# A change to a kernel

A Trainium2 kernel in raw Bass. Each change is traced through the code before it is run; then its result is given, and at the end why.

## The inputs

From the reference program:

~~~python
D_MODEL = 1024
BATCH = 1
SEQ = 512
DEPTH = 1
N_META = 16
BLOCK = 128
META_PAD = BLOCK - N_META
HEAD_DIM = 64
SB_HEADS = (D_MODEL // 2) // HEAD_DIM
RWKV_HEADS = (D_MODEL // 2) // HEAD_DIM
SB_WIDTH = SB_HEADS * HEAD_DIM
RWKV_WIDTH = RWKV_HEADS * HEAD_DIM
MIX_WIDTH = SB_WIDTH + RWKV_WIDTH
D_FF = 2816
W_LORA = 32
A_LORA = 32
G_LORA = 96
N_RWKV_COLS = 3 * RWKV_WIDTH + W_LORA + A_LORA + G_LORA
IN_COLS = 3 * SB_WIDTH + N_RWKV_COLS
RMS_EPS = 1e-6
LNX_EPS = 64e-5
GRID_W = 64
A_HEADS = 4
B_HEADS = 8
NA_ROWS_MAX = 8
NA_COLS = 16
C_HEADS = 8
C_KV_HEADS = 2
WINDOW = 128
T5_BUCKETS = 32
T5_MAX_DIST = 128
N_BRANCH = 3
BRANCH_W = 512
A_COLS = 3 * A_HEADS * 2 * HEAD_DIM
B_COLS = 3 * B_HEADS * HEAD_DIM
C_COLS = (C_HEADS + 2 * C_KV_HEADS) * HEAD_DIM
IN_COLS_2 = A_COLS + B_COLS + C_COLS
EPS = 1e-6
NEG = -1e30
_drawn_inputs = setup_inputs
def setup_inputs(seed=0):
    out = dict(first_inputs(seed))
    for name, value in second_inputs(seed + 1).items():
        if name != "x":
            out[name + "_2"] = value
    return out
def setup_inputs(seed=0):
    import zlib
    import numpy as np
    out = dict(_drawn_inputs(seed))
    spreads = {}
    factors = {'ffn1_norm': 4.651,
     'mix_norm': 2.909,
     'rwkv_w_up': 3.522,
     'rwkv_k_k': 20.167,
     'rwkv_k_a': 2.77,
     'rwkv_lnx_w': 21.291,
     'rwkv_lnx_b': 21.362,
     'ffn2_norm': 6.824,
     'lambda_q2_2': 4.614,
     'lambda_k2_2': 175.288,
     'subln_gain_2': 2.885,
     'sink_logits_2': 66.333,
     'norm_ffn2_2': 3.049}
    for name, (base, spread) in spreads.items():
        noise = np.random.default_rng([zlib.crc32(name.encode()), seed]).standard_normal(out[name].shape)
        drawn = base * np.exp(spread * noise) if base else spread * noise
        out[name] = __import__('jax').numpy.asarray(drawn.astype(out[name].dtype))
    for name, factor in factors.items():
        out[name] = (out[name] * factor).astype(out[name].dtype)
    return out
~~~

## The kernel

This version passes the check below. Parts that the changes do not touch are left out, as marked.

~~~python
import itertools
import math
from contextlib import ExitStack
import numpy as np
import concourse.bass as bass
from concourse import mybir
F32 = mybir.dt.float32
F32R = mybir.dt.float32r
ALU = mybir.AluOpType
ACT = mybir.ActivationFunctionType
AX = mybir.AxisListType
D = 1024
DT = D // 128
# ... lines 14 to 40 left out
NREL = L + SEQ - 1
# ... lines 42 to 45 left out
    at = 0
    for name, n in [("ffn1_norm", 8), ("mix_norm", 8), ("ffn2_norm", 8), ("final_norm", 8),
                    ("mu", 12), ("mu_wa", 1), ("mu_g", 1), ("w0", 4), ("a0", 4), ("k_k", 4),
                    ("k_a", 4), ("r_k", 4), ("lnx_w", 4), ("lnx_b", 4), ("norm_ffn1_2", 8),
                    ("norm_mix_2", 8), ("norm_ffn2_2", 8), ("final_norm_2", 8), ("subln", 1),
                    ("lq1", 1), ("lk1", 1), ("lq2", 1), ("lk2", 1)]:
        VECS[name] = at
        at += n
    return at
NVEC = _vec_columns()
LEVELS = [2, 4, 8, 16, 32]
CONSTS = {name: 128 * i for i, name in enumerate(
    ["ident", "ones", "pair_ones", "sb_mask", "head_of", "of_head_0", "of_head_1", "of_head_2", "of_head_3", "center"])}
C_CHUNK = 128 * len(CONSTS)
CHUNK = {name: C_CHUNK + 64 * i for i, name in enumerate(
    ["neg_strict", "incl", "strict", "incl_again", "first_t", "first_u", "ident", "ident_again"]
    + [f"level_{b}" for b in LEVELS])}
C_RESET = C_CHUNK + 64 * len(CHUNK)
NCONST = C_RESET + L
def shape_constants():
    c = np.zeros((128, NCONST), np.float32)
    p, f = np.arange(128)[:, None], np.arange(128)[None, :]
    def put(name, m):
        c[:, CONSTS[name]:CONSTS[name] + 128] = m
    put("ident", p == f)
    put("ones", 1)
    put("pair_ones", p // CH == f // CH)
    put("center", (p == f) - (p // CH == f // CH) / CH)
    put("head_of", f % 32 == 2 * (f // 32) + p // CH)
    for i in range(4):
        put(f"of_head_{i}", p % 32 == 2 * i + f // CH)
    put("sb_mask", np.where(f == 127, -NEG, np.where(f < p, 0.0, NEG)))
    def put_chunk(name, m):
        c[:, CHUNK[name]:CHUNK[name] + CH] = m
    s, t = p % CH, np.arange(CH)[None, :]
    put_chunk("neg_strict", np.where(s < t, -1.0, 0.0))
    put_chunk("strict", s < t)
    for name in ("incl", "incl_again"):
        put_chunk(name, s <= t)
    put_chunk("first_t", np.where((s // 2 == t // 2) & (s % 2 == 1) & (t % 2 == 0), -1.0, 0.0))
    put_chunk("first_u", np.where((s // 2 == t // 2) & (s % 2 == 0) & (t % 2 == 1), -1.0, 0.0))
    for name in ("ident", "ident_again"):
        put_chunk(name, s == t)
    for b in LEVELS:
        put_chunk(f"level_{b}", (s // (2 * b) == t // (2 * b)) & (s // b % 2 == 0) & (t // b % 2 == 1))
    reset = np.ones(L, np.float32)
    reset[0] = 0
    reset[NM::CH] = 0
    c[:, C_RESET:C_RESET + L] = reset
    return c
def bucket_onehot():
    rel = 511 - np.arange(NREL)
    n = np.abs(rel)
    nf = np.maximum(n, 1).astype(np.float32)
    large = 8 + (np.log(nf / np.float32(8)) / np.float32(math.log(16)) * np.float32(8)).astype(np.int32)
    bucket = np.where(rel > 0, 16, 0) + np.where(n < 8, n, np.minimum(large, 15))
    onehot = (np.arange(32)[:, None] == bucket[None]).astype(np.float32)
# ... lines 103 to 114 stand in the diff
    steps += [("part", 2, 0), ("p", last, 7), ("p", last, 3), ("p", last, 4), ("part", 2, 1)]
    return steps + [("down", 2, m) for m in range(DT)]
STEPS_OF_FFN = ffn_steps()
def ffn_ring(f):
    def downs(c):
        return [[("down", f, c, m)] for m in range(DT)]
    ring = [[("ab", f, 0)], [("c", f, 0), ("d", f, 0)], [("ab", f, 1)]]
    for n in range(FT - 1):
        ring += [[("e", f, n), ("c", f, n + 1)], [("g", f, n), ("d", f, n + 1)], [("f", f, n)]]
        if n + 1 in BEFORE_DOWN:
            ring += downs(BEFORE_DOWN[n + 1])
        if n + 2 < FT:
            ring.append([("ab", f, n + 2)])
    last = downs(2)
    return ring + [[("e", f, FT - 1), ("g", f, FT - 1)]] + last[:1] + [[("f", f, FT - 1)]] + last[1:]
def t3_made(f, i):
    return 1 if f == 0 else 4 * f - 3 + i + 1
class Weights:
    def __init__(self, dram):
        stages = [("ffn", 0), [(name, i) for name, i in PROJECTIONS], [("w_out", m) for m in range(DT)], ("ffn", 1), ("ffn", 2)]
        second = []
        for name, n in (("a_q", 4), ("a_k", 4), ("a_v", 4), ("b_q", 4), ("b_k", 4), ("b_v", 4),
                        ("c_q", 4), ("c_v", 1), ("c_k", 2)):
            second += [(name, i) for i in range(n)]
        gates = []
        for m in range(DT):
            for b in BRANCHES:
                gates += [("w_gate_2", b * DT + m), ("w_branch_2", b * DT + m)]
        stages += [second, gates + [("w_out_2", m) for m in range(DT)], ("ffn", 3)]
        self.done, ring, steps = {}, [], 0
        for stage in stages:
            if stage[0] == "ffn":
                f = stage[1]
                ring += ffn_ring(f)
                for kind, x, y in STEPS_OF_FFN:
                    if kind == "p" or kind == "down":
                        steps += 1
                        self.done[kind, f, x, y] = steps
            else:
                ring += [[unit] for unit in stage]
                for unit in stage:
                    steps += 1
                    self.done[unit] = steps
        self.items, self.at, self.half, self.freed = [], {}, [], []
        pairs, last = [], 0
        for held in ring:
            for x, item in enumerate(held):
                self.at[item] = len(self.items)
                self.items.append(item)
                value = 0
                if item[0] == "f":
                    self.half.append((NSPLIT, None))
                    value, last = last, self.done["p", item[1], item[2], 4]
                else:
                    self.half.append((len(pairs) % NSPLIT, x if len(held) == 2 else None))
# ... lines 170 to 172 left out
                self.freed.append(max(value, self.freed[-1] if self.freed else 0))
            if held[0][0] != "f":
                pairs.append(held)
        self.order_loads(dram)
    def ends_of(self, held):
        step = {"c": 5, "d": 6, "e": 7, "g": 3}
# ... lines 179 to 184 left out
    def order_loads(self, dram):
# ... lines 186 to 188 left out
        def load(key, view, slot, rank, until):
            filled[slot] += 1
            self.loads.append((key, view))
# ... lines 192 to 220 left out
SEMAPHORES = (
# ... lines 222 to 224 left out
    + ["w_hi", "w_lo", "w_used",
       "n_hi", "n_lo", "sq", "acc", "rsum", "root", "inv", "spread", "rt",
# ... lines 227 to 256 left out
    at = {}
    for i, (name, _) in enumerate(takes):
        at[name] = (i % slots, takes[i - slots][1] if i >= slots else ("load", 0))
    return at
def pairs_in_turn(takes, released, first=0):
    at = {}
    for i, (name, end) in enumerate(takes):
        pair = (first + i) % 4
        at[name] = (pair, (released[2 * pair], released[2 * pair + 1]))
# ... lines 266 to 291 left out
    for u, step in mixer_order(units, "PE"):
# ... lines 293 to 302 left out
    for u, step in mixer_order(units, "ACT"):
# ... lines 304 to 317 left out
    for u, step in mixer_order(units, "DVE"):
# ... lines 319 to 341 left out
def build(nc, dram, out):
    ctx = ExitStack()
    with ctx:
# ... lines 345 to 357 left out
        X, at = place("X", 0, DT, L)
        WR, at = place("WR", at, NR, SLOT)
        WH, at = place("WH", at, NSPLIT, SLOT, dtype=F32R)
        WL, at = place("WL", at, NSPLIT, SLOT, dtype=F32R)
        CST, at = place("CST", at, NCONST)
        VEC, at = place("VEC", at, NVEC)
        RT, at = place("RT", at, L)
        TMP, at = place("TMP", at, 4, L)
        SM, at = place("SM", at, 64)
        ENDS, at = place("ENDS", at, 4, 1 + SEQ // CH)
# ... lines 368 to 370 left out
        NHI, at = place("NHI", at, DT, L, dtype=F32R)
        NLO, at = place("NLO", at, DT, L, dtype=F32R)
# ... lines 373 to 375 left out
        OPH, at = place("OPH", AT_N, 6, 4, HALF, dtype=F32R)
        OPL, at = place("OPL", at, 6, 4, HALF, dtype=F32R)
        HH_A, at = place("HH_A", at, HS // 2, L, dtype=F32R)
        FILLER, _ = place("FILLER", at, 512)
        HL_A, at = place("HL_A", at, HS // 2, L, dtype=F32R)
        T4H, at = place("T4H", at, 4, HALF, dtype=F32R)
        WH_LAST, at = place("WH_LAST", at, 512, dtype=F32R)
        WL_LAST, at = place("WL_LAST", at, 512, dtype=F32R)
        assert at <= FREE + 16 * L + 5 * SEQ
        HH_B, at = place("HH_B", FREE + 16 * L + 5 * SEQ, HS // 2, L, dtype=F32R)
        HL_B, at = place("HL_B", at, HS // 2, L, dtype=F32R)
        TMPU, at = place("TMPU", at, 2, L)
        META, at = place("META", at, 2, DT, NM)
        FOLD, at = place("FOLD", at, 24)
        T14, at = place("T14", FREE + 22 * L + 10 * SEQ, 4, HALF)
        G12, at = place("G12", at, 2, HALF)
        T2F, at = place("T2F", at, 4, HALF)
        T3F, at = place("T3F", at, 4, HALF)
        WR_MORE, _ = place("WR_MORE", at - 8 * HALF, NX, SLOT)
        SUMS, at = place("SUMS", at, 4, 512)
        T4L, at = place("T4L", at, 4, HALF, dtype=F32R)
        NEGS, at = place("NEGS", at, 4, 8)
        assert at <= total_cols // 8 * 8 - 2 * L
        PS = ctx.enter_context(nc.psum_tensor("PS", [128, 8, 512], F32))
        bias_rows = nc.dram_tensor("bias_rows", [2, 12, NREL], F32).ap()
        KEEP = FREE + DT * L
        Y_S, at = place("Y_S", FREE - 192, 4, L)
        AT_KAPPA = at
        assert AT_KAPPA + 4 * LP == KEEP
        QK, at = place("QK", KEEP, 8, L)
# ... lines 406 to 412 left out
        WA, at = place("WA", AT_RKV + 12 * LP, L)
# ... lines 414 to 419 left out
        LORA, at = place("LORA", AT_END, 2, 512)
        KROOT, at = place("KROOT", at, HALF)
        assert at <= total_cols
        T_EVEN, at = place("T_EVEN", FREE, 3, L)
        assert at <= AT_KAPPA
        T_LAST, at = place("T_LAST", at_t, L)
        assert at <= AFTER_BONUS
        WORK = [(T_EVEN[:, 0, :], T_EVEN[:, 1, :], T_EVEN[:, 2, :]), (TMP[:, 2, :], TMP[:, 3, :], T_LAST)]
        KEEPS, at = place("KEEPS", AT_N, 4, 1344)
        PROD, at = place("PROD", at, 1344)
        assert at <= FREE - 192
        RENEW, at = place("RENEW", AT_END, 1344)
        assert at <= total_cols
        TURNED = [TMP.rearrange("p a n -> p (a n)")[:, 0:1792], AFTER]
        LORA_G, at = place("LORA_G", AT_END, 512)
        SMALL_1, at = place("SMALL_1", at, 768)
        assert at <= total_cols
        chunk_homes, chunk_turned = [], []
        flat_tmp = TMP.rearrange("p a n -> p (a n)")
        def chunk_home(s, at, small):
# ... lines 440 to 446 left out
            chunk_homes.append((NB, XC, TU, *rest))
            chunk_turned.append(BCV)
            return at
        at = chunk_home(0, AT_N, None)
        at = chunk_home(1, at, SMALL_1)
        at = chunk_home(2, at, flat_tmp[:, 0:768])
        assert at <= FREE - 192
        at = chunk_home(3, KEEP, flat_tmp[:, 768:1536])
        RS, SA = (flat_tmp[:, 1536 + 256 * i:1792 + 256 * i].rearrange("p (a n) -> p a n", a=4) for i in range(2))
        ST, at = place("ST", at, 2, 4, HD)
        STT, at = place("STT", at, 4, HD)
        BCV4, at = place("BCV4", at, 3, 4, HD)
        chunk_turned.append(BCV4)
        Y_R, _ = place("Y_R", AT_RKV - 4 * L, 4, L)
        assert at <= AT_RKV - 4 * L
        CEN, at = place("CEN", AFTER_BONUS, 4, L)
        HROOT, at = place("HROOT", at, 128)
# ... lines 464 to 466 left out
        QK2, at = place("QK2", FREE, 22, L)
        VA, at = place("VA", at, 5, 512)
        VB, at = place("VB", at, 5, 512)
        VC, AFTER_V = place("VC", at, 5, 128)
        ROWS, at = place("ROWS", AFTER_V, 2, NREL)
        HOT, at = place("HOT", at, NREL)
        TAB, at = place("TAB", at, 12)
        WIN, at = place("WIN", at, NREL)
        YL, at = place("YL", AFTER_V, 8, SEQ, dtype=F32R)
        VT, _ = place("VT", AFTER_V + 8 * SEQ - 64, 4, L)
        OA, at = place("OA", at, 16, 128)
        VMB, at = place("VMB", at, 6, 128)
        STAT, at = place("STAT", at, 6, 5, 2)
        NSINK, at = place("NSINK", at, NH)
        NORMS, at = place("NORMS", at, 4, 16)
        SQUARED, at = place("SQUARED", at, 128)
        assert at <= total_cols
        flat = TMP.rearrange("p a n -> p (a n)")
        VBO = flat[:, 0:1536].rearrange("p (a n) -> p a n", a=3)
        VCT = TMP[:, 3, :]
        YH, at = place("YH", FREE, 12, SEQ, dtype=F32R)
        MH, at = place("MH", at, DT, SEQ, dtype=F32R)
        ML_FIRST, _ = place("ML_FIRST", at, 2, SEQ, dtype=F32R)
        YL_C, at = place("YL_C", FREE + 22 * L, 4, SEQ, dtype=F32R)
        ML_REST, at = place("ML_REST", at, DT - 2, SEQ, dtype=F32R)
        ML = [ML_FIRST[:, m, :] if m < 2 else ML_REST[:, m - 2, :] for m in range(DT)]
        assert at <= AFTER_V - 640
        P, at = place("P", AT_N, 6, L)
        PT, at = place("PT", at, 2, 896)
        HANK, at = place("HANK", at, 2, 912)
        BIAS, at = place("BIAS", at, 3, 544)
# ... lines 498 to 503 left out
        def pcols(pair, R, lo=0, hi=128):
# ... lines 505 to 520 left out
        def heads_takes(root, sem):
            first = [(("head", sem, 0), (sem, 1)), (("root", root), ("rt", ROOTS[root]))]
# ... lines 523 to 530 left out
        def project_1_takes():
            takes = []
            for j in range(14):
                takes.append((("shift", j), ("sh_raw", j + 1)))
                if j == 0:
                    takes.append((("root", 1), ("rt", ROOTS[1])))
                if j in LORA_BEHIND:
                    takes += lora_takes(LORA_BEHIND.index(j))
                if j == NORMS_BEHIND:
                    takes.append((("ss",), ("kroot", 1)))
# ... lines 541 to 553 left out
        def ffn_banks(f, released):
            for kind, x, y in STEPS_OF_FFN:
# ... lines 556 to 559 left out
                if kind == "root":
                    s = FFN[f][5]
                    pair_of["root", s] = (2, (released[4], ("c12", FT * (f - 1) + FT - 1) if f == 2 else released[5]))
                    released[4] = released[5] = ("rt", ROOTS[s])
                if kind == "spread" and f == 2:
                    pair_of["root", 3] = (3, (released[6],))
                    released[6] = ("rt", ROOTS[3])
                if kind in ("part", "down") and ("down", f, x, y) not in pair_of:
                    pair = down_pair(f, x, y)
                    pair_of["down", f, x, y] = (pair, (released[2 * pair], released[2 * pair + 1]))
                    released[2 * pair] = released[2 * pair + 1] = ("d_t", 24 * f + 8 * x + y + 1)
        released = {bank: ("load", 0) for bank in range(8)}
        ffn_banks(0, released)
        pair_of.update(pairs_in_turn(project_1_takes(), released, 1))
        released = {bank: ("load", 0) for bank in range(8)}
        for m in range(PARTED):
            released[(5, 7, 1)[m]] = ("w_added", m + 1)
        for m, pair in zip(range(PARTED, DT), (0, 1, 2, 3, 1)):
            pair_of["w_out", m] = (pair, (released[2 * pair],))
            released[2 * pair] = ("w_added", m + 1)
        ffn_banks(1, released)
        ffn_banks(2, released)
        takes = heads_takes(5, "qk2") + value_takes("a_v", 5, "v_out2")
        takes += [(("brow", x), ("rowc", 3)) for x in range(2)]
        takes += [(("head", "qk2", i), qk2_made(i)) for i in range(8, 21)]
        takes += [(("b_t", x), ("v_out2", 13)) for x in range(4)]
        takes += [(("head", "qk2", i), qk2_made(i)) for i in range(21, C_LAST)]
        takes += [(("c_t",), ("v_out2", 15)), (("lam",), ("lam", 3)), (("head", "qk2", C_LAST), qk2_made(C_LAST))]
        pair_of.update(pairs_in_turn(takes, released, 0))
        takes = []
        for i in range(3 * DT):
            takes += [(("g_gate", i), ("g_scaled", i + 1)), (("g_branch", i), ("g_prod", i + 1))]
        takes += [(("w_out_2", m), ("w_added", DT + m + 1)) for m in range(DT)]
        released = {bank: ("load", 0) for bank in range(8)}
        pair_of.update(pairs_in_turn(takes, released, 0))
        ffn_banks(3, released)
        pair_of.update(pairs_in_turn([(("root", 7), ("rt", ROOTS[7]))], released, 3))
        def wait_all(q, events):
            for name, value in events:
                q.wait_ge(name, value)
        ACC_BASE = {1: 0, 2: 7, 5: 16, 6: 23, 7: 26}
        def acc_after(s, k):
            return 10 + 2 * (k - 1) + s - 2 if s in (3, 4) else ACC_BASE[s] + k
        tmp_of, tmp_end, tmp_next = {}, {x: ("load", 0) for x in range(4)}, [0]
        def tmp_in_turn(takes):
            for name, end in takes:
                x = tmp_next[0] % 4
                tmp_next[0] += 1
                tmp_of[name], tmp_end[x] = (x, tmp_end[x]), end
        def tmp_of_ffn(f):
            for m in range(FT):
                tmp_of["h", f, m], tmp_end[m % 4] = (m % 4, tmp_end[m % 4]), ("h_lo", FT // 2 * f + m // 2 + 1)
        def square_tmp(s):
            return [(("sq", s, k), ("acc", ACC_BASE[s] + k)) for k in range(1, DT)]
        rsq_at = {}
# ... lines 615 to 621 stand in the diff
                        end = ("rsum", 5 if f == 2 else s + 1)
                    else:
                        rsq_at[t, k] = len(rsq_at) + 1
                        end = ("rsq", rsq_at[t, k])
                    slot = {0: k % 4, 1: (0, 2, 3, 2, 0, 1, 2, 3)[k], 2: 2 * (k % 2) + x, 3: (0, 2, 3, 2, 0, 1, 2, 3)[k]}[f]
                    tmp_of["sq", t, k], tmp_end[slot] = (slot, tmp_end[slot]), end
        square_tmp_ffn(0)
        tmp_of_ffn(0)
        tmp_in_turn(square_tmp(1) + [(("shift", i), ("sh_mix", i + 1)) for i in range(14)])
        square_tmp_ffn(1)
        tmp_of_ffn(1)
        square_tmp_ffn(2)
        tmp_of_ffn(2)
        takes = square_tmp(5) + [(("kept", x), ("a_val", 48)) for x in range(4)]
        for m in range(DT):
            takes += [(("g", m, 0), ("g_sum", 2 * m + 1)), (("g", m, 1), ("g_sum", 2 * m + 2)),
                      (("g", m, 2), ("m_lo", m + 1))]
        tmp_in_turn(takes)
        square_tmp_ffn(3)
        tmp_of_ffn(3)
        tmp_in_turn(square_tmp(7))
        tmp_of.update({("shift", j): (j % 2, ("sh_mix", j - 1) if j > 1 else ("acc", ACC_BASE[2])) for j in range(14)})
        heads_2 = ([("a_q", i) for i in range(4)] + [("a_k", i) for i in range(4)] + [("b_q", i) for i in range(4)]
                   + [("b_k", i) for i in range(4)] + [("b_v", i) for i in range(4)] + [("c_q", i) for i in range(4)] + [("c_v", 0)] + [("c_k", i) for i in range(2)])
        heads_1 = [(name, i) for i in range(4) for name in ("in_q", "in_k")]
        units = mixer_units()
        count = mixer_counts(units)
        heads_of = [u for u in units if u[0] in ("a", "b", "c")]
        place_of = {u: k for k, u in enumerate(heads_of)}
        def ahead(u, n):
            k = place_of[u] - n
            return heads_of[k] if k >= 0 else None
        def backwards(slot, first, dims):
            at = HANK[:, slot, first:first + 1]
            return bass.AP(tensor=at.tensor, offset=at.offset,
                           ap=[list(at.ap[0])] + [[-step, n] for step, n in dims])
        def split_unit(i):
            slot, half = W.half[i]
            if slot == NSPLIT:
                return WH_LAST, WL_LAST
            cols = slice(0, SLOT) if half is None else slice(512 * half, 512 * half + 512)
            return WH[:, slot, cols], WL[:, slot, cols]
        def raw_slot(slot):
            return WR[:, slot, :] if slot < NR else WR_MORE[:, slot - NR, :]
        def raw_blocks(f, n):
            slot = W.slot["raw", f, n, 0]
            at = WR[:, slot:slot + 2, :] if slot < NR else WR_MORE
            return at.rearrange("p a (b n) -> p (a b) n", n=512)
        def wait_raw(q, key):
            q.wait_ge("w_in%d" % W.slot[key], W.loaded[key])
        def pe_product(e, q, pair_name, parts, halves, R, done, ready=None, order=None):
            pair, free = pair_of[pair_name]
            wait_all(q, free)
            kt, total = 0, sum(n for _, n in parts)
            for name, n in parts:
# ... lines 677 to 695 left out
        def pe_root(e, q, s, R):
            pair, free = pair_of["root", s]
# ... lines 698 to 703 left out
        def pe_spread(e, q, s, R):
            pair, _ = pair_of["root", s]
            q.wait_ge("inv", s + 1)
            q.wait_ge(*pair_of["root", s][1][0])
# ... lines 708 to 712 left out
        def act_root(e, q, s, R):
            pair, _ = pair_of["root", s]
# ... lines 715 to 717 left out
            e.activation(RCOL[:, first:5], PS[:, 2 * pair + 1, HALF + first:HALF + 5], ACT.Sqrt, bias=EPSV[:, 0:1],
                         scale=1.0 / D).then_inc(S["root"], 1)
        def act_spread(e, q, s, R):
            pair, _ = pair_of["root", s]
# ... lines 722 to 725 left out
        def dve_root(e, q, s, R):
            first = tiles_in(R)[0][0]
            q.wait_ge("root", s + 1)
            e.reciprocal(RCOL[:, first:5], RCOL[:, first:5]).then_inc(S["inv"], 1)
# ... lines 730 to 742 left out
        def act_split(e, q, i):
            if i < len(W.items):
                src = split_source(q, i)
                w = src.shape[1]
                q.wait_ge("w_used", W.freed[i])
                e.activation(split_unit(i)[0][:, 0:w], src, ACT.Copy).then_inc(S["w_hi"], 1)
        def dve_split(e, q, i):
            if i < len(W.items):
# ... lines 751 to 754 left out
                src = split_source(q, i)
                w = src.shape[1]
                hi, lo = split_unit(i)
                q.wait_ge("w_hi", i + 1)
                e.tensor_tensor(lo[:, 0:w], src, hi[:, 0:w].bitcast(F32), ALU.subtract).then_inc(S["w_lo"], 1)
# ... lines 760 to 788 left out
        def act_square(e, q, s, k, R):
# ... lines 790 to 792 left out
            else:
                slot, free = tmp_of["sq", s, k]
                q.wait_ge(*free)
                e.activation(tcols(TMP[:, slot, :], R), tcols(X[:, k, :], R), ACT.Square).then_inc(S["sq"], 1)
        def pool_squares(e, q, s, R, end=DT):
            for k in range(1, end):
# ... lines 799 to 801 left out
                e.tensor_tensor(tcols(ACC, R), tcols(ACC, R), tcols(TMP[:, slot, :], R),
# ... lines 803 to 923 left out
                            ALU.subtract).then_inc(S["t3_lo"], 1)
        def dve_late_operands(e, q, f, part):
            w = wide(FFN[f][0])
            if part == 0 and f:
                dve_third(e, q, f, 3)
                dve_third_low(e, q, f, 2)
            elif part == 0:
                for i in range(4):
                    dve_third(e, q, f, i)
            if part == 1 and f:
                dve_third_low(e, q, f, 3)
            elif part == 1:
                q.wait_ge("t3_hi", 1)
                e.tensor_tensor(OPL[:, 5, :, 0:w], T3F[:, :, 0:w], OPH[:, 5, :, 0:w].bitcast(F32),
                                ALU.subtract).then_inc(S["t3_lo"], 1)
            if part == 2:
                q.wait_ge("t4_hi", f + 1)
                e.tensor_tensor(T4L[:, :, 0:w], T14[:, :, 0:w], T4H[:, :, 0:w].bitcast(F32), ALU.subtract).then_inc(S["t4_lo"], 1)
        TWO_PAIR = pair_of["root", 4][0]
        NEW_SUMS = PS[:, 2 * TWO_PAIR + 1, HALF:HALF + 5]
        OLD_SUMS = PS[:, 2 * TWO_PAIR + 1, HALF + 8:HALF + 12]
        def act_to_meta(e, q, m):
            def squares():
                for s, dst, gain in ((3, ACC, 1.0), (4, ACC_2, vec("final_norm", m))):
                    if m > 0:
                        slot, free = tmp_of["sq", s, m]
                        q.wait_ge(*free)
                        dst = TMP[:, slot, :]
                    e.activation(dst[:, NM:L], X[:, m, NM:L], ACT.Square, scale=gain).then_inc(S["sq"], 1)
            act_operands(e, q, 2, m, squares)
            if m == 0:
                q.wait_ge("meta_gain", 1)
                for x in range(2):
                    e.activation(OPH[:, x, :, 0:NM], META[:, 0, 4 * x:4 * x + 4], ACT.Copy).then_inc(S["meta_hi"], 1)
                e.activation(META[:, 1], X[:, :, 0:NM], ACT.Square).then_inc(S["meta_sq"], 1)
        def dve_to_meta(e, q, m):
            if m == 0:
                q.wait_ge("small", 48)
                gains = VEC[:, VECS["norm_ffn1_2"]:VECS["norm_ffn1_2"] + DT].unsqueeze(2).broadcast_to([128, DT, NM])
                e.tensor_tensor(META[:, 0], X[:, :, 0:NM], gains, ALU.mult).then_inc(S["meta_gain"], 1)
                q.wait_ge("meta_gain", 1)
            dve_operands(e, q, 2, m)
            if m == 1:
                q.wait_ge("meta_hi", 2)
                for x in range(2):
                    e.tensor_tensor(OPL[:, x, :, 0:NM], META[:, 0, 4 * x:4 * x + 4], OPH[:, x, :, 0:NM].bitcast(F32),
                                    ALU.subtract).then_inc(S["meta_lo"], 1)
                q.wait_ge("meta_sq", 1)
                e.tensor_reduce(ACC_2[:, 0:NM], META[:, 1].rearrange("p k n -> p n k"), axis=AX.X,
                                op=ALU.add).then_inc(S["meta_acc"], 1)
        def pool_to_meta(e, q):
            for k in ADDED_BY_POOL[2]:
                for s, dst in ((3, ACC), (4, ACC_2)):
                    done = acc_after(s, k)
                    slot, _ = tmp_of["sq", s, k]
# ... lines 979 to 990 stand in the diff
                    data = ACC_2 if t == 4 else ACC
                else:
                    data = TMP[:, tmp_of["sq", t, k][0], :]
                    q.wait_ge("sq", 24 + 2 * k + t - 2 if f == 2 else DT * s + k + 1)
                for i, a, n in tiles_in(R):
                    last = e.matmul(at[:, i:i + 1], data[:, a:a + 128], cst("ones", 128, 1), start=opens, stop=k == DT - 1,
                                    skip_group_check=True)
                    opens = False
                if k == DT - 1:
                    last.then_inc(S["rsum"], 1)
                elif src is not None:
                    last.then_inc(S["rsq"], 1)
        def pe_sums_after(e, q, f, step):
            if f == 1 and step in (("down", 2, DT - 2), ("down", 2, DT - 1)):
                pe_square_sums(e, q, 2, TMP, step[2] - 2, opens=step[2] == DT - 2)
            if step == ("p", 0, 1):
                if f == 0:
                    q.wait_ge("sq", 1)
                    pe_square_sums(e, q, f, None, 0, opens=True)
                    for k in range(1, 3):
                        pe_square_sums(e, q, f, TMP, k)
# ... lines 1012 to 1028 stand in the diff
            e.tensor_scalar(W_EPS[:, 1:5], OLD_SUMS, EPS / D, EPS * EPS, ALU.mult, ALU.add).then_inc(S["two_w"], 1)
            q.wait_ge("two_w", 2)
            e.scalar_tensor_tensor(out=RCOL, in0=NEW_SUMS, scalar=1.0 / D, in1=W_EPS, op0=ALU.mult,
                                   op1=ALU.add).then_inc(S["folded"], 1)
        def dve_two_roots(e, q):
            q.wait_ge("root", 4)
            e.reciprocal(RCOL, RCOL).then_inc(S["inv"], 1)
            q.wait_ge("root", 5)
            e.reciprocal(RCOL_1, RCOL_1).then_inc(S["inv"], 1)
        def act_two_roots(e, q):
            q.wait_ge("folded", 1)
            e.activation(RCOL, RCOL, ACT.Sqrt).then_inc(S["root"], 1)
            e.activation(RCOL_1, OLD_SUMS, ACT.Sqrt, bias=EPSV[:, 0:1], scale=1.0 / D).then_inc(S["root"], 1)
        def pe_folded_spread(e, q):
            q.wait_ge("inv", 4)
            q.wait_ge("root", 5)
            q.wait_ge(*pair_of["root", 4][1][0])
            for i, a, n in tiles_in(FULL):
                o = PS[:, 2 * TWO_PAIR, a - NM:a - NM + n] if i else PS[:, 2 * TWO_PAIR + 1, 0:NM]
                last = e.matmul(o, RCOL[:, i:i + 1].broadcast_to([128, 128]), cst("ident", 128, n),
                                start=True, stop=True)
            last.then_inc(S["spread"], 1)
        def act_folded_spread(e, q):
            q.wait_ge("spread", 4)
            e.activation(RT[:, NM:L], PS[:, 2 * TWO_PAIR, 0:SEQ], ACT.Copy).then_inc(S["rt"], 1)
            e.activation(RT[:, 0:NM], PS[:, 2 * TWO_PAIR + 1, 0:NM], ACT.Copy).then_inc(S["rt"], 1)
        def pe_old_spread(e, q):
            pair, free = pair_of["root", 3]
            q.wait_ge("inv", 5)
            wait_all(q, free)
            for i, a, n in tiles_in(REAL):
                last = e.matmul(PS[:, 2 * pair, a - NM:a - NM + n], RCOL_1[:, i - 1:i].broadcast_to([128, 128]),
                                cst("ident", 128, n), start=True, stop=True)
            last.then_inc(S["spread"], 1)
        def act_old_spread(e, q):
            q.wait_ge("spread", 5)
            e.activation(ACC_2[:, NM:L], PS[:, 2 * pair_of["root", 3][0], 0:SEQ], ACT.Copy).then_inc(S["rt"], 1)
        def pe_filler(e, q, times):
            q.wait_ge("filled", 1)
            for _ in range(times):
                e.matmul(PS[:, 3, :], FILLER[:, 0:128], FILLER, start=True, stop=True, skip_group_check=True)
        def pe_step(e, q, f, n, s):
            R, ng = FFN[f][0], FFN[f][4]
            b, w = FT * f + n, wide(R)
            if s in (1, 2, 5):
                q.wait_ge(*bank_free[f, n, s])
            if s == 6:
                q.wait_ge("r1", b + 1)
            if s == 7:
                q.wait_ge("r2", b + 1)
            if s == 3:
                q.wait_ge("r5", b + 1)
            o = PS[:, du_bank(n, s), 0:w]
            if s == 4:
                q.wait_ge("c22", b + 1)
# ... lines 1084 to 1113 left out
        def tmp_pair(R, j):
            return TMP[:, 2 * j % 4:2 * j % 4 + 2, (0 if R is FULL else NM):L]
        def du_tile(n, x):
            return TMPU[:, x, :] if n % 2 else TMP[:, (n + x) % 4, :]
# ... lines 1118 to 1142 left out
        def pe_ffn(e, q, f):
            R, s = FFN[f][0], FFN[f][5]
            for kind, x, y in STEPS_OF_FFN:
# ... lines 1146 to 1150 left out
                elif kind == "spread":
# ... lines 1152 to 1165 left out
        def act_ffn(e, q, f, after):
# ... lines 1167 to 1169 left out
            for step in STEPS_OF_FFN:
# ... lines 1171 to 1189 left out
                if kind == "root" and f == 2:
                    act_two_roots(e, q)
                elif kind == "root":
# ... lines 1193 to 1196 left out
                elif kind == "spread":
# ... lines 1198 to 1218 left out
        def dve_first_tile(e, q, f, n):
            R, s, b, j = FFN[f][0], FFN[f][5], FT * f + n, n // 2
            t = tcols(TMP[:, 2 * j % 4, :], R)
            q.wait_ge("c11", b + 1)
            q.wait_ge("c12", b + 1)
            if n % 2 == 0:
                q.wait_ge("rt", ROOTS[s])
                e.tensor_tensor(t, t, tcols(RT, R), ALU.mult).then_inc(S["e0"], 1)
            else:
                q.wait_ge("silu", FT // 2 * f + j + 1)
                e.tensor_tensor(t, t, tcols(TMPU[:, 0, :], R), ALU.mult).then_inc(S["e0"], 1)
        def dve_second_tile(e, q, f, n):
            R, b, j = FFN[f][0], FT * f + n, n // 2
            t, u = TMP[:, (2 * j + 1) % 4, :], TMPU[:, 1, :]
            q.wait_ge("c22", b + 1)
            q.wait_ge("w_used", DONE["p", f, n, 4])
            for x in range(2):
                src = PS[:, du_bank(n, 4), 0:wide(R)] if x == 0 else half_of(u if n % 2 else t, R, 1)
                by = half_of(t if n % 2 else RT, R, x)
                e.scalar_tensor_tensor(out=half_of(t, R, x), in0=src, scalar=-1.0, in1=by, op0=ALU.mult,
                                       op1=ALU.mult).then_inc(S["e1"], 1)
        def down_tile(c, m):
            return (TMPU if c == 2 else T14.rearrange("p a n -> p (a n)").rearrange("p (a n) -> p a n", a=2))[:, m % 2, :]
        def dve_down(e, q, f, c, m):
            R, s = FFN[f][0], FFN[f][5]
            done, t = 24 * f + 8 * c + m + 1, down_tile(c, m)
            q.wait_ge("w_used", DONE["down", f, c, m])
            q.wait_ge("rt", ROOTS[s])
            e.tensor_tensor(tcols(t, R), pcols(pair_of["down", f, c, m][0], R), tcols(RT, R), ALU.mult).then_inc(S["d_t"], 1)
            if f == 2 and c == 0:
                q.wait_ge("rt", ROOTS[3])
                e.scalar_tensor_tensor(out=X[:, m, NM:L], in0=X[:, m, NM:L], scalar=vec("final_norm", m),
                                       in1=ACC_2[:, NM:L], op0=ALU.mult, op1=ALU.mult).then_inc(S["normed"], 1)
                q.wait_ge("normed", m + 1)
            q.wait_ge("d_t", done)
            e.scalar_tensor_tensor(out=tcols(X[:, m, :], R), in0=tcols(t, R), scalar=0.5, in1=tcols(X[:, m, :], R),
                                   op0=ALU.mult, op1=ALU.add).then_inc(S["added"], 1)
        def dve_ffn(e, q, f, after):
            R, s = FFN[f][0], FFN[f][5]
            w = wide(R)
            dve_split(e, q, U["ab", f, 1])
            dve_late_operands(e, q, f, 0)
            for step in STEPS_OF_FFN:
                kind, x, y = step
                b = FT * f + x
                if kind == "p" and y == 1:
                    if x == 0:
                        dve_sum(e, q, f, 0, 3)
                    for i in freed_by(f, step):
                        dve_split(e, q, i)
                    if x == 0:
                        dve_late_operands(e, q, f, 1)
                if kind == "p" and y == 2:
                    t = half_of(du_tile(x, 0), R, 0)
                    q.wait_ge("r1", b + 1)
                    q.wait_ge("w_used", DONE["p", f, x, 2])
                    e.tensor_tensor(t, t, PS[:, du_bank(x, 2), 0:w], ALU.add).then_inc(S["c11"], 1)
                    for i in freed_by(f, step):
                        dve_split(e, q, i)
                if kind == "p" and y == 7:
# ... lines 1279 to 1284 stand in the diff
                    q.wait_ge("r5", b + 1)
                    q.wait_ge("w_used", DONE["p", f, x, 7])
                    e.tensor_tensor(t, t, PS[:, du_bank(x, 7), 0:w], ALU.add).then_inc(S["c22"], 1)
                    if x + 2 < FT and U["e", f, x + 1] in freed:
                        dve_sum(e, q, f, x + 2, 1)
                if kind == "p" and y == 3:
                    t = half_of(du_tile(x, 0), R, 1)
                    q.wait_ge("r2", b + 1)
                    q.wait_ge("w_used", DONE["p", f, x, 3])
                    e.tensor_tensor(t, t, PS[:, du_bank(x, 3), 0:w], ALU.add).then_inc(S["c12"], 1)
                    if x + 1 < FT:
                        for i in freed_by(f, ("p", x + 1, 5)):
                            dve_split(e, q, i)
                    dve_first_tile(e, q, f, x)
                    for i in freed_by(f, step):
                        dve_split(e, q, i)
# ... lines 1301 to 1310 stand in the diff
                    dve_second_tile(e, q, f, x)
                    for i in freed_by(f, step):
                        dve_split(e, q, i)
                if kind == "root" and f == 2:
                    dve_folded_sums(e, q)
                if kind == "part" and y == 1:
                    dve_low_hidden(e, q, f, FT - 1)
                if kind == "down" and f == 3 and x == 2 and y == DT - 1:
                    dve_end(e, q)
                elif kind == "down":
                    dve_down(e, q, f, x, y)
                    for i in freed_by(f, step):
                        dve_split(e, q, i)
                    if x == 2:
                        after(y)
        def end_half(x):
            return slice(NM + 256 * x, NM + 256 * x + 256)
        END_PAIR, LAST_PAIR = pair_of["root", 7][0], pair_of["down", 3, 2, DT - 1][0]
        LAST_SQUARES = TMP[:, tmp_of["sq", 7, DT - 1][0], :]
        def end_sums(x):
            return PS[:, 2 * END_PAIR + 1, 2 * x:2 * x + 2]
        def pe_end_sums(e, q, x):
            for src in (ACC, LAST_SQUARES):
                for t in range(2):
                    a = NM + 256 * x + 128 * t
                    last = e.matmul(end_sums(x)[:, t:t + 1], src[:, a:a + 128], cst("ones", 128, 1),
                                    start=src is ACC and t == 0, stop=src is not ACC, skip_group_check=True)
                q.wait_ge("sq", DT * 7 + DT + x)
            last.then_inc(S["rsum"], 1)
        def pe_end_spread(e, q, x):
            q.wait_ge("inv", 8 + x)
            for t in range(2):
                last = e.matmul(PS[:, 2 * END_PAIR, 256 * x + 128 * t:256 * x + 128 * t + 128],
                                RCOL[:, 2 * x + t:2 * x + t + 1].broadcast_to([128, 128]), cst("ident"), start=True, stop=True)
            last.then_inc(S["spread"], 1)
        def pe_end(e, q):
            _, free = pair_of["down", 3, 2, DT - 1]
            wait_all(q, free)
            first, end = CHUNKS[2]
            i = U["down", 3, 2, DT - 1]
            q.wait_ge("w_lo", i + 1)
            wh, wl = split_unit(i)
            for x in range(2):
                for t in range(first, end):
                    if x == 1 and t == first + 2:
                        q.wait_ge("acc", ACC_BASE[7] + 6)
                        wait_all(q, pair_of["root", 7][1])
                        pe_end_sums(e, q, 0)
                    if x == 1 and t == first + 6:
                        pe_end_spread(e, q, 0)
                    cols = slice(128 * (t - first), 128 * (t - first) + 128)
                    hi, lo = (h[:, end_half(x)] for h in h_tile(t))
                    o = PS[:, 2 * LAST_PAIR + x, 0:256]
                    e.matmul(o, wh[:, cols], hi, start=t == first, stop=False)
                    e.matmul(o, wh[:, cols], lo, start=False, stop=False)
# ... lines 1366 to 1369 left out
        def act_end(e, q):
            q.wait_ge(*tmp_of["sq", 7, DT - 1][1])
            for x in range(2):
# ... lines 1373 to 1375 left out
                e.activation(RCOL[:, 2 * x:2 * x + 2], end_sums(x), ACT.Sqrt, bias=EPSV[:, 0:1],
                             scale=1.0 / D).then_inc(S["root"], 1)
        def dve_end(e, q):
            q.wait_ge("normed", DT)
            for x in range(2):
# ... lines 1381 to 1386 left out
                q.wait_ge("root", 8 + x)
# ... lines 1388 to 1498 left out
        def dve_project_1(e, q):
            for j, name in enumerate(SHIFTED):
                if j != 1:
                    dve_split(e, q, U[name] + 2)
                if j == 0:
                    dve_root(e, q, 1, FULL)
# ... lines 1505 to 1566 left out
        def dve_shift(e, q, j, unit):
# ... lines 1568 to 1583 left out
            e.tensor_tensor(TMP[0:rows, slot, :], RAW[0:rows, r, 0:L], RAW[0:rows, r, 1:L + 1],
                            ALU.subtract).then_inc(S["sh_diff"], 1)
            q.wait_ge("sh_diff", j + 1)
            e.scalar_tensor_tensor(out=dst, in0=TMP[0:rows, slot, :], scalar=mu, in1=RAW[0:rows, r, 1:L + 1],
# ... lines 1588 to 1799 left out
        for c, k in mixed_order:
            if k == 0:
                chunk_takes += [(("nb", c), ("nb", c + 1)), (("xc", c), ("xc", c + 1))]
            if k == 1:
                tus += 1
                tu_at[c, 0] = tus
                two_takes.append((("tus", c), ("t1", c + 1)))
# ... lines 1807 to 1809 left out
            if k == 2:
                chunk_takes.append((("xv", c), ("vh", c + 1)))
            if 3 <= k < 13 and k % 2 == 1:
                pm_at[c, (k - 3) // 2] = len(pm_at) + 1
                chunk_takes.append((("half", c, (k - 3) // 2), ("pm", len(pm_at))))
            if 3 <= k < 13 and k % 2 == 0:
                tus += 1
                tu_at[c, (k - 2) // 2] = tus
                two_takes.append((("corner", c, (k - 4) // 2), ("tu", tus)))
            if k == 12 and 2 <= c < 6:
                chunk_takes.append((("bs", c - 2), ("bonus", c - 1)))
            if k == 13:
                chunk_takes.append((("ks", c), ("rs", c + 1)))
            if k == 14:
                chunk_takes.append((("solve", c), ("sa", c + 1)))
# ... lines 1825 to 1837 left out
        def pe_rwkv(e, q):
# ... lines 1839 to 1845 left out
            for c, k in mixed_order:
# ... lines 1847 to 1859 left out
                if k == 1:
# ... lines 1861 to 1870 left out
                    if c == 0:
                        for g, parts in enumerate(((BETA, CHI), (VV,))):
                            bank, free = chunk_bank["first", g]
                            q.wait_ge(*free)
                            for w, src in enumerate(parts):
                                for p in range(4):
                                    at = 256 * w + 64 * p
                                    last = e.matmul(PS[HD:128, bank, at:at + 64], src[HD:128, p, tok],
# ... lines 1879 to 1882 left out
                    for g, src in enumerate((BETA, CHI, VV)):
                        bank, free = chunk_bank["tr", c, g]
                        q.wait_ge(*free)
                        for p in range(4):
                            last = e.transpose(PS[0:width, bank, 128 * p:128 * p + 128],
                                               src[:, p, CH * c:CH * c + width], cst("ident"))
# ... lines 1889 to 2077 left out
        def pe_head_norm(e, q):
# ... lines 2079 to 2083 left out
            for c in range(4):
                q.wait_ge("csq", c + 1)
                for a in range(4):
                    last = e.matmul(PS[32 * a:32 * a + 32, SUM_BANK, 0:128], cst("head_of")[:, 32 * c:32 * c + 32],
                                    TMP[:, c, NM + 128 * a:NM + 128 * a + 128], start=c == 0, stop=c == 3)
# ... lines 2089 to 2112 left out
        def act_head_norm(e, q):
            act_split(e, q, U["w_out", 2])
            q.wait_ge("state", 9)
            for c in range(4):
                q.wait_ge("m1", c + 1)
                e.activation(TMP[:, c, NM:L], PS[:, CEN_BANK[c], :], ACT.Square).then_inc(S["csq"], 1)
# ... lines 2119 to 2276 left out
        def dve_project_2(e, q):
# ... lines 2278 to 2280 left out
            for i, name in enumerate(heads_2):
                if i != 1:
                    dve_split(e, q, U[name] + 2)
                if i == 0:
                    dve_root(e, q, 5, FULL)
# ... lines 2286 to 2289 left out
                elif i == C_V:
# ... lines 2291 to 2598 left out
        def sync_strip(e, q, kind, h):
# ... lines 2600 to 2607 left out
            for row, head, first, dims, at, n in pieces:
                src = bass.AP(tensor=bias_rows.tensor, offset=(row * 12 + head) * NREL + first, ap=[[1, 128]] + dims)
# ... lines 2610 to 2612 left out
                e.dma_start(dst, src).then_inc(S["hank%d" % (s % 2)], 16)
# ... lines 2614 to 2651 left out
        def act_gates(e, q):
# ... lines 2653 to 2657 left out
            for m in range(DT):
                for j, b in enumerate(BRANCHES):
                    t, (slot, _) = 3 * m + j, tmp_of["g", m, j]
                    tt = TMP[:, slot, 0:SEQ]
# ... lines 2662 to 2671 left out
        def dve_gates(e, q):
# ... lines 2673 to 2680 left out
            for m in range(DT):
                for j, b in enumerate(BRANCHES):
                    t, (slot, free) = 3 * m + j, tmp_of["g", m, j]
                    tt = TMP[:, slot, 0:SEQ]
# ... lines 2685 to 2709 left out
                    if j > 0:
                        q.wait_ge("g_prod", t + 1)
                        q.wait_ge("g_sum", 2 * m + j - 1)
                        e.tensor_tensor(tt, tt, TMP[:, tmp_of["g", m, j - 1][0], 0:SEQ], ALU.add).then_inc(S["g_sum"], 1)
# ... lines 2714 to 2886 left out
    for n, at in (("a", 0), ("b", 1536)):
# ... lines 2888 to 2902 left out
        at = 8 * (first - SEEN[g])
# ... lines 2904 to 2917 left out
~~~

## The check

Each version is built for the chip and then run in the instruction-level simulator with its race detector on. The run must end, and the outputs must be finite and agree with the reference within bounds. A version can fail by a data race, a semaphore race, a deadlock, NaN or inf, wrong values, a read of memory that it has not written, or a refusal by the build. The simulator fills memory that was never written with NaN and refuses most reads of bytes that still belong to an earlier tile.

## Change 1, to the kernel above

~~~diff
--- before.py
+++ after.py
@@ -103,12 +103,15 @@
     window = np.where(n <= WINDOW, 0.0, NEG).astype(np.float32)
     return onehot, np.tile(window[None], (12, 1))
 def ffn_steps():
-    steps = [("p", 0, 1), ("p", 0, 5), ("p", 0, 2), ("root", 0, 0), ("p", 0, 6)]
+    steps = [("p", 0, 1), ("p", 0, 5), ("p", 0, 2), ("p", 0, 6)]
     for n in range(1, FT):
-        steps += [("p", n, 1), ("p", n, 2), ("p", n - 1, 7)]
+        steps += [("p", n, 1), ("p", n, 2)]
+        if n == 1:
+            steps.append(("root", 0, 0))
+        steps += [("p", n - 1, 7), ("p", n, 5)]
         if n == 1:
             steps.append(("spread", 0, 0))
-        steps += [("p", n, 5), ("p", n - 1, 3), ("p", n, 6), ("p", n - 1, 4)]
+        steps += [("p", n - 1, 3), ("p", n, 6), ("p", n - 1, 4)]
         if n in BEFORE_DOWN:
             steps += [("down", BEFORE_DOWN[n], m) for m in range(DT)]
     last = FT - 1
@@ -615,7 +618,7 @@
         def square_tmp_ffn(f):
             s = FFN[f][5]
             for k in range(1, DT):
-                for x, t in ((1, 4), (0, 3)) if f == 2 else ((0, s),):
+                for x, t in (((0, 3), (1, 4)) if k == 6 else ((1, 4), (0, 3))) if f == 2 else ((0, s),):
                     if k in ADDED_BY_POOL[f]:
                         end = ("acc", acc_after(t, k))
                     elif k == DT - 1:
@@ -979,12 +982,12 @@
                     q.wait_ge("sq", 24 + 2 * k + s - 2)
                     q.wait_ge("acc", done - 2 if k > 1 else 0)
                     e.tensor_tensor(dst[:, NM:L], dst[:, NM:L], TMP[:, slot, NM:L], ALU.add).then_inc(S["acc"], 1)
-        def pe_square_sums(e, q, f, src, k, opens=False):
+        def pe_square_sums(e, q, f, src, k, opens=False, norms=(4, 3)):
             s = FFN[f][5]
             pair, free = pair_of["root", s]
             if opens:
                 q.wait_ge(*free[1])
-            for t in ((4, 3) if f == 2 else (s,)):
+            for t in (norms if f == 2 else (s,)):
                 R = FFN[f][0] if f != 2 or src is None and t == 4 else REAL
                 at = PS[:, 2 * pair + 1, HALF:HALF + 5] if t != 3 else PS[:, 2 * pair + 1, HALF + 7:HALF + 12]
                 if src is None:
@@ -1012,17 +1015,30 @@
                 elif f != 2:
                     q.wait_ge("acc", ACC_BASE[FFN[f][5]] + 3)
                     pe_square_sums(e, q, f, None, 0, opens=True)
-            if step == ("p", 0, 5):
-                if f == 2:
+            if f == 0 and step == ("p", 0, 5):
+                pe_square_sums(e, q, f, TMP, 3)
+                pe_square_sums(e, q, f, TMP, 4)
+            if f == 0 and step == ("p", 0, 2):
+                for k in range(5, DT):
+                    pe_square_sums(e, q, f, TMP, k)
+            if f in (1, 3):
+                for k, at in ((4, ("p", 0, 5)), (5, ("p", 0, 2)), (6, ("p", 0, 6)), (7, ("p", 1, 1))):
+                    if step == at:
+                        pe_square_sums(e, q, f, TMP, k)
+            if f == 2:
+                if step == ("p", 0, 5):
                     q.wait_ge("acc", acc_after(4, 3))
                     q.wait_ge("meta_acc", 1)
-                    pe_square_sums(e, q, f, None, 0)
-                if f == 0:
-                    pe_square_sums(e, q, f, TMP, 3)
-                pe_square_sums(e, q, f, TMP, 6 if f == 2 else 4)
-            if step == ("p", 0, 2):
-                for k in range(7 if f == 2 else 5, DT):
-                    pe_square_sums(e, q, f, TMP, k)
+                    pe_square_sums(e, q, f, None, 0, norms=(3,))
+                    pe_square_sums(e, q, f, TMP, 6, norms=(3,))
+                if step == ("p", 0, 2):
+                    pe_square_sums(e, q, f, TMP, 6, norms=(4,))
+                if step == ("p", 0, 6):
+                    pe_square_sums(e, q, f, None, 0, norms=(4,))
+                if step == ("p", 1, 1):
+                    pe_square_sums(e, q, f, TMP, 7, norms=(4,))
+                if step == ("p", 1, 2):
+                    pe_square_sums(e, q, f, TMP, 7, norms=(3,))
         def dve_folded_sums(e, q):
             q.wait_ge("rsum", 5)
             e.tensor_copy(W_EPS[:, 0:1], EPSV[:, 0:1]).then_inc(S["two_w"], 1)
@@ -1279,6 +1295,10 @@
                     if x >= 2 and x % 2 == 0:
                         dve_low_hidden(e, q, f, x - 1)
                     freed = freed_by(f, step)
+                    if x == 0 and f == 2:
+                        dve_two_roots(e, q)
+                    elif x == 0:
+                        dve_root(e, q, s, R)
                     for i in freed:
                         dve_split(e, q, i)
                     t = half_of(du_tile(x, 1), R, 1)
@@ -1301,10 +1321,6 @@
                 if kind == "p" and y == 6:
                     if x == 0:
                         dve_late_operands(e, q, f, 2)
-                        if f == 2:
-                            dve_two_roots(e, q)
-                        else:
-                            dve_root(e, q, s, R)
                     for i in freed_by(f, step):
                         dve_split(e, q, i)
                 if kind == "p" and y == 4:
~~~

### Trace

1. The diff, hunk by hunk.
 - `ffn_steps`: `("root",0,0)` moves from behind `("p",0,2)` to behind `("p",1,2)`. `("spread",0,0)` moves from before `("p",1,5)` to after it. This touches pair 2 (banks 4, 5), bank 6 for ffn 2, and `released`.
 - `square_tmp_ffn`: for ffn 2 and k=6 the norm order becomes 3, then 4. This touches `rsq_at` and TMP slots 0 and 1.
 - `pe_square_sums`: a `norms` argument.
 - `pe_sums_after`: sums spread over more steps. This touches `rsq`, `rsum`, ACC, ACC_2, TMP and the sums' bank.
 - `dve_ffn`: the reciprocals move from `("p",0,6)` to `("p",0,7)`. This touches `inv` and RCOL.

2. Step order. Old PE order: p01, p05, p02, root, p06, p11, p12, p07, spread, p15, p03. New: p01, p05, p02, p06, p11, p12, root, p07, p15, spread, p03. The sequence of "p" steps alone is the same, so `steps += 1` in `Weights` numbers `done` identically and `freed_by` keeps its order.

3. Does the later root entry see a different `released[4]`/`released[5]`? Only if p11 or p12 occupies bank 4 or 5. In the old order root had already set `released[4] = released[5] = ("rt", ROOTS[s])` before p11 and p12, and PE issued those two before spread. On bank 4 or 5 they would have waited for an `rt` that follows spread in the same PE queue. The earlier version ran, so they are elsewhere. The allocation body (lines 556-559) is left out; this follows from the printed release.

4. Is p15 on bank 4 or 5, which would now deadlock before spread? `du_bank` is left out, but the evidence constrains it. P1, P6, P7 and P4 form one chain, P5 and P3 another, and P2 is read by `c11`. For ffn 2 the open waits on `("c12", FT*(f-1)+FT-1)`. With FT=22 that is 43, which is n=20 of ffn 1, so the P5/P3 chain of n=20 appears to hold bank 5. Tile n=0 cannot hold it, because the sums are accumulating there. A rotation of pairs 0, 1, 2 by n%3, with P2 on banks 6 and 7, fits: n=20 gives pair 2, n=0 pair 0, n=1 pair 1. Then p15 is bank 3. This is an inference, not a printed line.

5. Bank 6 in ffn 2. `pair_of["root", 3] = (3, (released[6],))` is now taken after p15. Under that rotation p15 leaves bank 6 alone, and its last holder is P2 of n=0, freed by `c11`. DVE issues that at p02, long before spread.

6. `pe_filler` writes `PS[:, 3, :]`. Could it now fall on p15's live bank? Its call is left out. FILLER shares bytes with HL_A, written once the hidden tiles' low parts start, which suggests a use only early on. A call inside the spread branch would be harmful, but nothing printed puts one there.

7. ffn 2, `rsq` numbering. The allocator counts k=4: norms 4, 3; k=5: 4, 3; k=6: now 3, 4. PE issues k=4 and k=5 with default `(4, 3)` after the last two downs of ffn 1, then k=6 norm 3 after p05 and norm 4 after p02. The orders match, so each `("rsq", n)` names its own tile.

8. TMP reuse in ffn 2. Slot is `2 * (k % 2) + x`: k=6 takes slot 0 (norm 3) and slot 1 (norm 4); k=7 takes 2 and 3. The hidden tile n=0 writes slots 0 and 1 (`du_tile`). Slot 0 is released after p05; p06 needs `r1`, and p06 follows. Slot 1 is released after p02; `r5` is first waited for at p07, by DVE. Slots 2 and 3 end with `rsum` 5 after p12, and are next needed at n=2. No cycle arises.

9. ffn 1 and 3. Slots are (0,2,3,2,0,1,2,3)[k]: k=4 in 0, 5 in 1, 6 in 2, 7 in 3. Sums come after p05, p02, p06, p11 respectively. `r1` waits for k=4, issued before p06; `r5` waits for k=5, before p07. Slots 2 and 3 are wanted only at n=2. ffn 0 keeps its positions: 3 and 4 after p05, 5 to 7 after p02.

10. `rsum`. In ffn 2 norm 4's k=7 comes after p11 and norm 3's after p12, making 4 and 5. `q.wait_ge("rsum", 5)` in `dve_folded_sums` sits at root, after p12. The shared ACC_2 group for norm 4 is added after p06, before its k=7, and the ACC group for norm 3 after p05. Nothing reads a partial sum.

11. Accumulation bits. The Trainium skill's PSUM page says a start clears the bits over the bank and quadrants, so a second start there would lose sums. Only k=4's first matmul in ffn 2 has `opens`; norm 4's column 0 is first written after p06 onto a clear bit and so overwrites. By step 3, p11 and p12 issue no start in bank 5.

12. Dropped waits? `acc_after(4, 3)` = 16 and `meta_acc` 1 are still waited on at p05, ahead of both ACC and ACC_2 reads in PE's queue. The later ACC_2 read at p06 is before `act_old_spread` writes ACC_2, which waits for `spread` 5 issued after it.

13. Reciprocals. DVE order is now p12, root, then p07 with `dve_two_roots` or `dve_root`. ACT's root comes before its p07 work, and needs `folded` (DVE root, earlier) or `rsum` (PE p11 at the latest). DVE blocks at p07 on `root` before that step's splits; `rsum` requires only PE work up to p12, whose splits precede. PE's spread then waits for `inv`, issued ahead of DVE's wait for p07 itself. No loop.

14. PSUM reads. In ffn 2 DVE and ACT read the sums after the final `rsum`, and the next PE write to bank 5 is spread, gated by `inv` and `root`. The PSUM page makes two engines in one bank and quadrant a collision; these waits separate PE from the two readers, and ACT's wait on `folded` separates its read from DVE's.

15. Weighing. Counters, slots and accumulations agree. The riskiest new access is p15 issued before spread, closed by the inferred bank 3 rather than a printed line; the filler call is the other unseen point. A fault there would appear as a deadlock, as a race, or as a clobbered product. The forecast is a pass.

Verdict before the run: it passes the check (chance of passing: 75 in 100).

### Result

The version passed the check. It also gave the right result on a Trainium2 chip.

## Why change 1 passed

A near version deadlocked:

~~~text
DeadlockException: Deadlock detected!
simulate(): machine quiescent with 18 timeline(s) still parked — deadlock:
  core 0 I-1217: parked on SemWait { wait: SyncWait { sync_type: semaphore, id: 150, ant_name: Some("s_sq"), wait_mode: sem_ge_imm, wait_value: Some(42), wait_reg: None }, receive_overhead_ns: 8 }
  core 0 I-15731: parked on SemWait { wait: SyncWait { sync_type: semaphore, id: 154, ant_name: Some("s_inv"), wait_mode: sem_ge_imm, wait_value: Some(4), wait_reg: None }, receive_overhead_ns: 12 }
[cut]
~~~

From that version to this one:

~~~diff
--- before.py
+++ after.py
@@ -1296,4 +1296,8 @@
                         dve_low_hidden(e, q, f, x - 1)
                     freed = freed_by(f, step)
+                    if x == 0 and f == 2:
+                        dve_two_roots(e, q)
+                    elif x == 0:
+                        dve_root(e, q, s, R)
                     for i in freed:
                         dve_split(e, q, i)
@@ -1318,8 +1322,4 @@
                     if x == 0:
                         dve_late_operands(e, q, f, 2)
-                        if f == 2:
-                            dve_two_roots(e, q)
-                        else:
-                            dve_root(e, q, s, R)
                     for i in freed_by(f, step):
                         dve_split(e, q, i)
~~~

The weakest place is the order of DVE's reciprocals against the root step. The first hunk puts `("root", 0, 0)` behind `("p", 1, 2)`, so DVE, which walks the same step list, meets `("p", 0, 6)` before root and `("p", 0, 7)` after it. In ffn 2, `dve_two_roots` opens with `q.wait_ge("root", 4)`. That value comes from `act_two_roots`, which first does `q.wait_ge("folded", 1)`, and `folded` is raised by `dve_folded_sums` in DVE's own root step.

The near version kept the reciprocals in `("p", 0, 6)`, so DVE waited for a value that depended on its own later instruction. The message fits: `s_inv` at 4 is the wait `q.wait_ge("inv", 4)` in `pe_folded_spread`. Roots 0, 1 and 2 give three increments; the fourth is the first reciprocal of `dve_two_roots`. The `s_sq` wait for 42 equals `DT * s + k + 1` with s = 5, k = 1, so it is likely a later stage's wait, starved.

The lines `if x == 0 and f == 2:` and `dve_two_roots(e, q)` under step 7 put the reciprocals after `dve_folded_sums`. The rule, from the code: one queue waits in program order, so an increment of its own that the wait depends on must precede the wait.

The trace in hindsight. The forecast was right. Step 13 decided it: "DVE order is now p12, root, then p07", with `folded` raised earlier on DVE. Steps 3 and 4 rest on the left-out allocation and `du_bank`; step 4 says so of its n%3 rotation, and steps 5, 11, 14 and 15 lean on one or both of them. Step 6 rests on the unseen filler call, and part of step 13 on left-out lines of `act_ffn`. The pass settles that neither bank doubt hangs or races in the simulator; the right result on the chip supports the same, while the exact banks stay unprinted.

To carry over. When a step is moved later in a list that several engines walk, check that each engine's waits on that step's results move behind it too, above all where the wait's chain runs through the same engine's own instruction in the moved step.
